# A change to a kernel

A Trainium2 kernel in Tile for eight cores. Each change is traced through the code before it is run; then its result is given, and at the end why.

## The inputs

From the reference program:

~~~python
D_MODEL = 1024
BATCH = 1
SEQ = 512
DEPTH = 1
D_MIX = D_MODEL
D_POOL = D_MIX // 2
D_CONV = D_MIX - D_POOL
POOL_WINDOWS = (2, 4, 8, 16)
N_POOL_GROUPS = len(POOL_WINDOWS)
POOL_GROUP_DIM = D_POOL // N_POOL_GROUPS
N_CONV_HEADS = 8
CONV_WIDTH = 3
D_IN_PROJ = D_POOL + 3 * D_CONV
N_EXPERTS = 32
TOP_K = 4
D_FF = D_MODEL
SWIGLU_LIMIT = 7.0
SWIGLU_ALPHA = 1.702
EXPERT_BLOCK = 128
PLE_DIM = 256
DEEPNORM_ALPHA = (2.0 * DEPTH) ** 0.25
DEEPNORM_BETA = (8.0 * DEPTH) ** -0.25
LN_EPS = 1e-5
kernel_name = "hybrid_pool_shortconv_moe_deepnorm"
_first_inputs = setup_float32
_narrow_inputs = setup_float32
~~~

The reference program's inputs, by name, type and shape, before any split over the cores:

~~~text
x: bfloat16 [1, 512, 1024]
p: bfloat16 [1, 1, 512, 256]
w_in: bfloat16 [1, 1024, 2048]
pool_mix: bfloat16 [1, 4, 128, 128]
pool_scale: bfloat16 [1, 512]
conv_w: bfloat16 [1, 3, 512]
w_out: bfloat16 [1, 1024, 1024]
ln1_g: bfloat16 [1, 1024]
ln1_b: bfloat16 [1, 1024]
router_w: bfloat16 [1, 1024, 32]
router_b: bfloat16 [1, 32]
w_gate_up: bfloat16 [1, 32, 1024, 2048]
b_gate_up: bfloat16 [1, 32, 2048]
w_down: bfloat16 [1, 32, 1024, 1024]
b_down: bfloat16 [1, 32, 1024]
ln2_g: bfloat16 [1, 1024]
ln2_b: bfloat16 [1, 1024]
ple_proj: bfloat16 [1, 256, 1024]
ple_gate_w: bfloat16 [1, 1024, 1024]
ple_gate_b: bfloat16 [1, 1024]
ln3_g: bfloat16 [1, 1024]
ln3_b: bfloat16 [1, 1024]
~~~

## The kernel

This version passes the check below.

~~~python
import numpy as np
import ml_dtypes
import concourse.bass as bass
import concourse.tile as tile
from concourse import mybir
BF = mybir.dt.bfloat16
F32 = mybir.dt.float32
ALU = mybir.AluOpType
ACTF = mybir.ActivationFunctionType
PSUM = bass.MemoryType.PSUM
SYNC = mybir.DependencyInfo(mybir.DependencyClass.Sync, mybir.DependencyReason.DATA)
AX = ("core_a", "core_b", "hbm")
ALPHA = 2.0 ** 0.25
S = 96
NE = 4
EPS = 1e-5
DEPTH = 5
NBX = 511 // S
def input_shard_spec():
    return {
        "w_gate_up": (None, AX, None, None),
        "b_gate_up": (None, AX, None),
        "w_down": (None, AX, None, None),
        "b_down": (None, AX, None),
    }
def _tables():
    bf = ml_dtypes.bfloat16
    ident = np.eye(128)
    t = np.arange(128)
    upper = (t[:, None] < t[None, :]).astype(np.float64)
    ones = np.ones((128, 128))
    sel = np.zeros((128, 4, 64))
    for p in range(128):
        for n in range(4):
            sel[p, n, n * 16 + p % 16] = 1.0
    avg = np.zeros((128, 128))
    for p in range(128):
        avg[p, p % 64] = 1.0 / 1024
        avg[p, p % 64 + 64] = 1.0 / 1024
    iota = np.broadcast_to(np.arange(S), (128, S))
    base = np.concatenate([ident, upper, ones, sel.reshape(128, 256), avg, iota], axis=1)
    pms = np.zeros((8, 128, 384))
    for r in range(8):
        w = (2, 4, 8, 16)[r // 2]
        pm = np.zeros((128, 3, 128))
        for tt in range(128):
            cnt = min(tt + 1, w)
            for k in range(w):
                if tt - k >= 0:
                    pm[tt - k, 0, tt] += 1.0 / cnt
                    pm[tt - k, 1, tt] += 1.0 / w
                else:
                    pm[tt - k + 128, 2, tt] += 1.0 / w
            pm[tt, 0, tt] -= 1.0
            pm[tt, 1, tt] -= 1.0
        pms[r] = pm.reshape(128, 384)
    return base.astype(bf), pms.astype(bf)
def kernel(tc, ins, outs):
    nc = tc.nc
    out = outs[0]
    cb_np, pm_np = _tables()
    cb_d = nc.inline_tensor(cb_np, name="cst_bf")
    pm_d = nc.inline_tensor(pm_np, name="cst_pool")
    x = ins["x"][0]
    w_in = ins["w_in"][0]
    w_out = ins["w_out"][0]
    wgu = ins["w_gate_up"][0]
    wdn = ins["w_down"][0]
    G8 = [list(range(8))]
    from contextlib import ExitStack
    with ExitStack() as st:
        wp = st.enter_context(tc.tile_pool(name="wring", bufs=12))
        cp = st.enter_context(tc.tile_pool(name="const", bufs=1))
        pp = st.enter_context(tc.tile_pool(name="psum", bufs=2, space=PSUM))
        recv1 = cp.tile([128, 4, 1024], BF, name="recv1")
        x1 = cp.tile([128, 2, 4, 512], BF, name="x1")
        gall = cp.tile([128, 4, 32], F32, name="gall")
        recv2 = cp.tile([128, 4, 1024], BF, name="recv2")
        every = cp.tile([128, 4, 1024], BF, name="every")
        cc = st.enter_context(tc.collective(
            replica_groups=G8, shared_outs=[recv1[:], x1[:], gall[:], recv2[:], every[:]], sems=8))
        sem = cc.sems
        pid = nc.partition_id()
        g = pid // 2
        chain = []
        def wdma(o, i):
            d = nc.sync.dma_start(out=o, in_=i)
            if len(chain) >= DEPTH:
                tc.add_manual_dep(d.ins, chain[-DEPTH].ins.name, SYNC, reason="throttle")
            chain.append(d)
            for _ in range(2 if len(chain) % 2 else 0):
                if pend:
                    nc.sync.dma_start(out=pend[0][0], in_=pend[0][1])
                    pend.pop(0)
            return d
        def after(i, *pre):
            for p_ in pre:
                tc.add_manual_dep(i.ins, p_.ins.name, SYNC, reason="order")
            return i
        stA = ExitStack()
        ap_ = stA.enter_context(tc.tile_pool(name="phaseA", bufs=1))
        xb = ap_.tile([128, 4, 1024], BF, name="xb")
        x_v = x.rearrange("(n p) d -> p n d", p=128)
        NCB = 768 + S
        cb = cp.tile([128, NCB], BF, name="cb")
        w_in_v = w_in.rearrange("(k p) (s c) -> p k s c", p=128, s=4)
        wi = {}
        for s_ in range(4):
            wi[s_] = ap_.tile([128, 8, 64], BF, name=f"wi{s_}")
        def wi_load(eng, s_):
            eng.dma_start(out=wi[s_][:], in_=w_in_v[:, :, s_, bass.ds(pid * 64, 64)])
        nc.scalar.dma_start(out=cb[:], in_=cb_d[:, :])
        nc.sync.dma_start(out=xb[:, 0:2], in_=x_v[:, 0:2])
        nc.sync.dma_start(out=xb[:, 2:4], in_=x_v[:, 2:4])
        wi_load(nc.scalar, 0)
        wi_load(nc.sync, 2)
        pm = ap_.tile([128, 3, 128], BF, name="pm")
        nc.scalar.dma_start(out=pm[:], in_=pm_d[bass.ds(pid, 1), :, :].squeeze(0).rearrange("p (i t) -> p i t", i=3))
        wi_load(nc.sync, 3)
        wi_load(nc.sync, 1)
        ident = cb[:, 0:128]
        upper = cb[:, 128:256]
        ones = cb[:, 256:384]
        vec1 = ap_.tile([4, 128], BF, name="vec1")
        cwv = ins["conv_w"][0][:, bass.ds(pid * 64, 64)]
        nc.gpsimd.dma_start(out=vec1[0:3, 0:64], in_=cwv)
        nc.gpsimd.dma_start(out=vec1[0:3, 64:128], in_=cwv)
        nc.gpsimd.dma_start(out=vec1[3:4, :], in_=ins["pool_scale"][:, bass.ds(g * 128, 128)])
        pmix = ap_.tile([64, 128], BF, name="pmix")
        nc.gpsimd.dma_start(out=pmix[:], in_=ins["pool_mix"][0].rearrange("g c d -> (g c) d")[bass.ds(pid * 64, 64), :])
        wo_p = ap_.tile([128, 1024], BF, name="wo_p")
        nc.sync.dma_start(out=wo_p[:], in_=w_out[bass.ds(g * 128, 128), :])
        wo_c = ap_.tile([128, 1024], BF, name="wo_c")
        for hh in range(2):
            nc.sync.dma_start(out=wo_c[64 * hh:64 * hh + 64, :], in_=w_out[bass.ds(pid * 64 + 512, 64), :])
        pend = []
        rw = ap_.tile([128, 8, 32], BF, name="rw")
        pend.append((rw[:], ins["router_w"][0].rearrange("(k p) e -> p k e", p=128)))
        vec = ap_.tile([80, 128], BF, name="vec")
        pend.append((vec[64:72, :], ins["ln1_g"][0].rearrange("(k c) -> k c", c=128)))
        pend.append((vec[72:80, :], ins["ln1_b"][0].rearrange("(k c) -> k c", c=128)))
        pend.append((vec[0:64, :], ins["b_gate_up"][0].rearrange("e (f c) -> (e f) c", c=128)))
        rb = ap_.tile([1, 32], BF, name="rb")
        pend.append((rb[:], ins["router_b"][:, :]))
        xo = cp.tile([128, 512], BF, name="xo")
        xo_v = x.rearrange("(n r j) d -> r n j d", n=4, r=8)
        for hh in range(2):
            pend.append((xo[64 * hh:64 * hh + 64, :], xo_v[bass.ds(pid, 1), :, :, 512 * hh:512 * hh + 512].squeeze(0)))
        bc = {}
        def bc_load(nm, pool=cp):
            t = pool.tile([128, 512], BF, name="bc_" + nm, bufs=1)
            bc[nm] = t
            return t[:], ins[nm][0].rearrange("(h f) -> h f", h=2).unsqueeze(1).to_broadcast([2, 64, 512])
        pend.append(bc_load("ln1_g"))
        pend.append(bc_load("ln1_b"))
        avgf = cp.tile([128, 128], F32, name="avgf")
        identf = cp.tile([128, 128], F32, name="identf")
        onesf = cp.tile([128, 64], F32, name="onesf")
        iota = cp.tile([128, S], F32, name="iota")
        mhalf = cp.tile([128, 1], F32, name="mhalf")
        nc.gpsimd.memset(onesf[:], 1.0)
        nc.gpsimd.memset(mhalf[:], -0.5)
        nc.gpsimd.tensor_copy(identf[:], ident)
        nc.gpsimd.tensor_copy(avgf[:], cb[:, 640:768])
        nc.gpsimd.tensor_scalar(iota[:], cb[:, 768:768 + S], -2000.0, None, ALU.add)
        gu_t, dn_t = {}, {}
        def load_gu(e, c):
            src = wgu[e].rearrange("(k p) (u f) -> p k u f", p=128, u=2)
            t = wp.tile([128, 8, 2, 256], BF, name="wch", tag="wch")
            gu_t[e, c] = t
            for u in range(2):
                for q in range(2):
                    wdma(t[:, 4 * q:4 * q + 4, u, :], src[:, 4 * q:4 * q + 4, u, 256 * c:256 * c + 256])
        def load_dn(e, d):
            src = wdn[e].rearrange("(f p) d -> p f d", p=128)
            t = wp.tile([128, 8, 512], BF, name="wch", tag="wch")
            dn_t[e, d] = t
            for q in range(4):
                wdma(t[:, 2 * q:2 * q + 2, :], src[:, 2 * q:2 * q + 2, 512 * d:512 * d + 512])
        for e in range(2):
            for c in range(4):
                load_gu(e, c)
            for d in range(2):
                load_dn(e, d)
        dumz = ap_.tile([128, 512], BF, name="dumz")
        nc.vector.memset(dumz[:], 0.0)
        wps = pp.tile([128, 512], F32, name="y", tag="y")
        for _ in range(8):
            nc.tensor.matmul(wps[:], dumz[:, 0:128], dumz[:], start=True, stop=True)
        xT = ap_.tile([128, 8, 514], BF, name="xT")
        nc.vector.memset(xT[:, :, 0:2], 0.0)
        for n in range(4):
            for q in range(2):
                ps = pp.tile([128, 4, 128], BF, name="tp", tag=("tp", "cmb")[q])
                for k in range(4):
                    kk = 4 * q + k
                    nc.tensor.transpose(ps[:, k, :], xb[:, n, 128 * kk:128 * kk + 128], ident)
                dst = xT[:, 4 * q:4 * q + 4, 2 + 128 * n:130 + 128 * n]
                if q == 0:
                    nc.vector.tensor_copy(dst, ps[:])
                else:
                    nc.scalar.copy(dst, ps[:])
        v_ps = pp.tile([128, 4, 64], F32, name="gu", tag="gu")
        for n in range(4):
            for k in range(8):
                vlast = nc.tensor.matmul(v_ps[:, n, :], xT[:, k, 2 + 128 * n:130 + 128 * n], wi[0][:, k, :], start=(k == 0), stop=(k == 7))
        ps = pp.tile([128, 4], BF, name="tp", tag="tp")
        after(nc.tensor.transpose(ps[:], vec1[:], ident[0:4, 0:4]), vlast)
        vc1 = ap_.tile([128, 4], F32, name="vc1")
        nc.vector.tensor_copy(vc1[:], ps[:])
        diag = ap_.tile([128, 3, 128], BF, name="diag")
        for q in range(3):
            nc.vector.tensor_scalar(diag[:, q, :], ident, vc1[:, q:q + 1], None, ALU.mult)
        v_sb = ap_.tile([128, 4, 64], BF, name="v_sb")
        nc.scalar.copy(v_sb[:], v_ps[:])
        def chan(dst, w, lo, cnt):
            for k in range(8):
                for hh in range(2):
                    nc.tensor.matmul(dst[64 * hh:64 * hh + 64, 0:cnt], w[:, k, :], xT[:, k, lo + 256 * hh:lo + 256 * hh + cnt], start=(k == 0), stop=(k == 7))
        c_ps = pp.tile([128, 258], F32, name="y", tag="y")
        chan(c_ps, wi[2], 0, 258)
        c_sb = ap_.tile([128, 258], F32, name="c_sb")
        nc.scalar.copy(c_sb[:], c_ps[:])
        d_ps = pp.tile([64, 4, 128], F32, name="cmb", tag="cmb")
        for n in range(4):
            nc.tensor.matmul(d_ps[:, n, :], v_sb[:, n, :], pm[:, min(n, 1), :], start=True, stop=(n == 0))
            if n:
                nc.tensor.matmul(d_ps[:, n, :], v_sb[:, n - 1, :], pm[:, 2, :], start=False, stop=True)
        vv_ps = pp.tile([128, 258], F32, name="y", tag="y")
        chan(vv_ps, wi[3], 0, 258)
        dT = ap_.tile([64, 4, 128], BF, name="dT")
        nc.scalar.copy(dT[:], d_ps[:])
        u_sb = ap_.tile([128, 258], BF, name="u_sb")
        nc.vector.tensor_mul(u_sb[:], vv_ps[:], c_sb[:])
        b_ps = pp.tile([128, 256], F32, name="gu", tag="gu")
        chan(b_ps, wi[1], 2, 256)
        yp_ps = pp.tile([128, 512], F32, name="cmb", tag="cmb")
        nc.tensor.matmul(yp_ps[:], pmix[:], dT[:].rearrange("c n t -> c (n t)"), start=True, stop=True)
        yP = ap_.tile([128, 512], BF, name="yP")
        nc.scalar.activation(yP[:], yp_ps[:], ACTF.Copy, scale=vc1[:, 3:4])
        cv_ps = pp.tile([128, 256], F32, name="tp", tag="tp")
        for k in range(3):
            nc.tensor.matmul(cv_ps[:], diag[:, k, :], u_sb[:, k:256 + k], start=(k == 0), stop=(k == 2))
        b_sb = ap_.tile([128, 256], F32, name="b_sb")
        nc.vector.tensor_copy(b_sb[:], b_ps[:])
        yC = ap_.tile([128, 256], BF, name="yC")
        nc.vector.tensor_mul(yC[:], cv_ps[:], b_sb[:])
        snd1 = ap_.tile([128, 2, 4, 512], BF, name="snd1")
        for d in range(2):
            sl = slice(512 * d, 512 * d + 512)
            for pr in range(2):
                two = []
                for hh in range(2):
                    n = pr + 2 * hh
                    ps = pp.tile([128, 512], F32, name="gu", tag=("gu", "y")[hh])
                    two.append((n, hh, ps))
                    nc.tensor.matmul(ps[:], yP[:, 128 * n:128 * n + 128], wo_p[:, sl], start=True, stop=False)
                for n, hh, ps in two:
                    nc.tensor.matmul(ps[:], yC[64 * hh:64 * hh + 64, 128 * pr:128 * pr + 128], wo_c[64 * hh:64 * hh + 64, sl], start=False, stop=True)
                for n, hh, ps in two:
                    if hh == 0:
                        nc.vector.tensor_copy(snd1[:, d, n, :], ps[:])
                    else:
                        nc.scalar.copy(snd1[:, d, n, :], ps[:])
            cc.remote_dma_broadcast_einops(recv1[:, :, sl], snd1[:, d], remote_sem=sem[d], rearrange="R (S j) n f -> S (R j) n f")
            cc.wait_inc(sem[d], 16, acquire=[recv1[:, :, sl]])
        ps = pp.tile([128, 80], BF, name="tp", tag="tp")
        nc.tensor.transpose(ps[:], vec[:], ident[0:80, 0:80])
        vcol = cp.tile([128, 80], F32, name="vcol")
        nc.vector.tensor_copy(vcol[:], ps[:])
        rwg = ap_.tile([128, 8, 32], F32, name="rwg")
        nc.vector.tensor_tensor(rwg[:], rw[:], vcol[:, 64:72].unsqueeze(2).to_broadcast([128, 8, 32]), ALU.mult)
        rwb = ap_.tile([128, 8, 32], F32, name="rwb")
        nc.vector.tensor_tensor(rwb[:], rw[:], vcol[:, 72:80].unsqueeze(2).to_broadcast([128, 8, 32]), ALU.mult)
        rbf = ap_.tile([1, 32], F32, name="rbf")
        nc.vector.tensor_copy(rbf[:], rb[:])
        cps = pp.tile([64, 2, 32], F32, name="tp", tag="tp")
        for k in range(8):
            nc.tensor.matmul(cps[:, 0, :], onesf[:, 0:64], rwg[:, k, :], start=(k == 0), stop=(k == 7))
        for k in range(8):
            nc.tensor.matmul(cps[:, 1, :], onesf[:, 0:64], rwb[:, k, :], start=(k == 0), stop=False)
        nc.tensor.matmul(cps[:, 1, :], onesf[0:1, 0:64], rbf[:], start=False, stop=True)
        c10 = ap_.tile([64, 2, 32], F32, name="c10")
        nc.vector.tensor_copy(c10[:], cps[:])
        dum = ap_.tile([64, 1], F32, name="dum")
        nc.scalar.activation(dum[:], c10[:, 0, 0:1], ACTF.Exp)
        def gather_own(recv):
            zp = pp.tile([128, 512], F32, name="cmb", tag="cmb")
            for hh in range(2):
                for n in range(4):
                    nc.tensor.matmul(zp[64 * hh:64 * hh + 64, :], cb[:, 384 + 64 * n:448 + 64 * n], recv[:, n, 512 * hh:512 * hh + 512], start=(n == 0), stop=(n == 3))
            return zp
        def zbuf(pool, nm):
            z = pool.tile([128, 513], F32, name=nm, bufs=1)
            nc.gpsimd.memset(z[:, 512:513], float(np.sqrt(512 * EPS)))
            return z
        def ln(pool, z, s2, gb, bb, outs_):
            nc.vector.tensor_scalar(s2[:, 2:3], s2[:, 0:1], -1.0, None, ALU.mult)
            sq = pool.tile([128, 513], BF, name="sq", tag="sq", bufs=1)
            nc.scalar.activation(sq[:], z[:], ACTF.Square, accum_out=s2[:, 1:2])
            mp = pp.tile([128, 3], F32, name="tp", tag="tp")
            mp_i = nc.tensor.matmul(mp[:], avgf[:], s2[:], start=True, stop=True)
            var = pool.tile([128, 1], F32, name="var", tag="var")
            nc.vector.tensor_scalar(var[:], mp[:, 0:1], mp[:, 2:3], mp[:, 1:2], ALU.mult, ALU.add)
            rstd = pool.tile([128, 1], F32, name="rstd", tag="rstd")
            nc.gpsimd.tensor_tensor(rstd[:], var[:], mhalf[:], ALU.pow)
            zg = pool.tile([128, 512], F32, name="zg", tag="zg", bufs=1)
            nc.vector.scalar_tensor_tensor(zg[:], z[:, 0:512], mp[:, 0:1], gb[:], ALU.subtract, ALU.mult)
            for o, cols in outs_:
                nc.vector.scalar_tensor_tensor(o[:, cols], zg[:, cols], rstd[:], bb[:, cols], ALU.mult, ALU.add)
            return mp, rstd, zg, mp_i
        lo, hi, full = slice(0, 256), slice(256, 512), slice(0, 512)
        def warm(cnt):
            wps = pp.tile([128, 512], F32, name="gu", tag="gu")
            for _ in range(cnt):
                nc.tensor.matmul(wps[:], cb[:, 0:128], cb[:, 0:512], start=True, stop=True)
        z = zbuf(ap_, "z")
        warm(8)
        zp = gather_own(recv1)
        s2 = cp.tile([128, 3], F32, name="s2a")
        nc.vector.scalar_tensor_tensor(z[:, 0:512], xo[:], ALPHA, zp[:], ALU.mult, ALU.add, accum_out=s2[:, 0:1])
        zT = []
        for q in range(2):
            ztp = pp.tile([128, 2, 128], F32, name="y", tag="y")
            for j in range(2):
                jj = 2 * q + j
                nc.tensor.transpose(ztp[:, j, :], z[:, 128 * jj:128 * jj + 128], identf[:])
            zTq = ap_.tile([128, 2, 128], F32, name=f"zT{q}")
            zT.append(zTq)
            nc.vector.tensor_copy(zTq[:], ztp[:])
        x1b = ap_.tile([128, 512], BF, name="x1b")
        x1f = cp.tile([128, 512], F32, name="x1f")
        ms, rstd, zg, _ = ln(ap_, z, s2, bc["ln1_g"], bc["ln1_b"], [])
        lp = pp.tile([64, 32], F32, name="gu", tag="gu")
        order = [0, 1, 4, 5, 2, 3, 6, 7]
        for k in order:
            nc.tensor.matmul(lp[:], zT[k % 4 // 2][:, k % 2, 64 * (k // 4):64 * (k // 4) + 64], rwg[:, k, :], start=(k == 0), stop=(k == 7))
        t1 = ap_.tile([64, 32], F32, name="t1")
        nc.vector.scalar_tensor_tensor(t1[:], c10[:, 0, :], ms[0:64, 2:3], lp[:], ALU.mult, ALU.add)
        lg = ap_.tile([64, 32], F32, name="lg")
        nc.vector.scalar_tensor_tensor(lg[:], t1[:], rstd[0:64, :], c10[:, 1, :], ALU.mult, ALU.add)
        mx = ap_.tile([64, 8], F32, name="mx")
        nc.vector.max(mx[:], lg[:])
        nm = ap_.tile([64, 1], F32, name="nm")
        nm_i = nc.vector.tensor_scalar(nm[:], mx[:, 0:1], -1.0, None, ALU.mult)
        ex = ap_.tile([64, 32], F32, name="ex")
        nc.scalar.activation(ex[:], lg[:], ACTF.Exp, bias=nm[:])
        dum2 = ap_.tile([64, 1], F32, name="dum2")
        nc.scalar.activation(dum2[:], ex[:, 0:1], ACTF.Sigmoid)
        after(nc.vector.scalar_tensor_tensor(x1b[:], zg[:], rstd[:], bc["ln1_b"][:], ALU.mult, ALU.add), nm_i)
        ssum = ap_.tile([64, 1], F32, name="ssum")
        exm = ap_.tile([64, 32], F32, name="exm")
        nc.vector.scalar_tensor_tensor(exm[:], lg[:], mx[:, 3:4], ex[:], ALU.is_ge, ALU.mult, accum_out=ssum[:])
        rs = ap_.tile([64, 1], F32, name="rs")
        nc.vector.reciprocal(rs[:], ssum[:])
        gown = ap_.tile([64, 32], F32, name="gown")
        gown_i = nc.vector.tensor_scalar(gown[:], exm[:], rs[:], None, ALU.mult)
        cc.remote_dma_broadcast_einops(gall[:], gown[:], remote_sem=sem[3], repeat="R (n j) f -> S (R j) n f", sizes={"n": 4})
        cc.remote_dma_broadcast_einops(x1[:], x1b[:], remote_sem=sem[2], repeat="R (h n j) f -> S (R j) h n f", sizes={"n": 4, "h": 2})
        cc.wait_inc(sem[3], 16, acquire=[gall[:]])
        cc.wait_inc(sem[2], 16, acquire=[x1[:]])
        vpid = nc.vector.partition_id()
        gl = cp.tile([128, 4, NE], F32, name="gl")
        nc.vector.tensor_copy(gl[:], gall[:, :, bass.ds(vpid * NE, NE)])
        ml = cp.tile([128, 4, NE], BF, name="ml")
        nc.vector.tensor_scalar(ml[:], gl[:], 0.0, None, ALU.is_gt)
        po_ps = pp.tile([128, 4, NE], F32, name="y", tag="y")
        for n in range(4):
            for i in range(n):
                nc.tensor.matmul(po_ps[:, n, :], ones, ml[:, i, :], start=(i == 0), stop=False)
            nc.tensor.matmul(po_ps[:, n, :], upper, ml[:, n, :], start=(n == 0), stop=True)
        tot_ps = pp.tile([128, NE], F32, name="gu", tag="gu")
        for n in range(4):
            po_last = nc.tensor.matmul(tot_ps[:], ones, ml[:, n, :], start=(n == 0), stop=(n == 3))
        wps = pp.tile([128, 512], F32, name="cmb", tag="cmb")
        for _ in range(5):
            after(nc.tensor.matmul(wps[:], cb[:, 0:128], cb[:, 0:512], start=True, stop=True), po_last)
        pm_ = cp.tile([128, 4, NE], F32, name="pm_")
        nc.vector.scalar_tensor_tensor(pm_[:], ml[:], -2000.0, po_ps[:], ALU.mult, ALU.add)
        Sd = cp.tile([128, NE, 4, S], BF, name="Sd")
        Gt = cp.tile([128, NE, 512], BF, name="Gt")
        def mk_Sd(dst, pos, *pre):
            after(nc.vector.tensor_tensor(dst, iota[:].unsqueeze(1).to_broadcast([128, 4, S]),
                                          pos.to_broadcast([128, 4, S]), ALU.is_equal), *pre)
        def mk_Gt(src, g_, dst, *pre):
            Sg = sp.tile([128, 4, S + 1], BF, name="Sg", tag="Sg")
            after(nc.vector.tensor_tensor(Sg[:, :, 0:S], src, g_.to_broadcast([128, 4, S]), ALU.mult), *pre)
            nc.vector.tensor_copy(Sg[:, :, S:S + 1], g_)
            ps = pp.tile([128, 4, 128], BF, name="tp", tag="tp")
            for n in range(4):
                nc.tensor.transpose(ps[0:S + 1, n, :], Sg[:, n, :], ident)
            nc.scalar.copy(dst[0:S + 1].rearrange("p (n t) -> p n t", n=4), ps[0:S + 1])
        mk_Sd(Sd[:, 0], pm_[:, :, 0:1])
        over = cp.tile([1, 2], F32, name="over")
        flag = cp.tile([1, 1], mybir.dt.int32, name="flag")
        thr = cp.tile([1, NBX], F32, name="thr")
        nc.gpsimd.tensor_scalar(thr[:], iota[0:1, 1:1 + NBX], 2000.0, float(S), ALU.add, ALU.mult)
        nc.vector.tensor_reduce(over[:, 0:1], tot_ps[0:1, :], mybir.AxisListType.X, ALU.max)
        hits = cp.tile([1, NBX], F32, name="hits")
        nc.vector.tensor_scalar(hits[:], thr[:], over[:, 0:1], 0.0, ALU.is_lt, ALU.add, accum_out=over[:, 1:2])
        nc.vector.tensor_copy(flag[:], over[:, 1:2])
        after(nc.vector.scalar_tensor_tensor(x1f[:], zg[:], rstd[:], bc["ln1_b"][:], ALU.mult, ALU.add), gown_i)
        stA.close()
        sp = st.enter_context(tc.tile_pool(name="phaseB", bufs=2, reuse_waits="tile"))
        ysb = sp.tile([128, NE, 1024], BF, name="ysb", bufs=1)
        nc.gpsimd.dma_start(out=ysb[S:S + 1, :, :], in_=ins["b_down"][:, :, :])
        for nm in ("ln2_g", "ln2_b", "ln3_g", "ln3_b"):
            o_, i_ = bc_load(nm, sp)
            nc.gpsimd.dma_start(out=o_, in_=i_)
        pgb = cp.tile([1, 1024], BF, name="pgb")
        nc.gpsimd.dma_start(out=pgb[:], in_=ins["ple_gate_b"][:, :])
        pown = cp.tile([64, 256], BF, name="pown")
        nc.gpsimd.dma_start(out=pown[:], in_=ins["p"][0, 0].rearrange("(n r j) d -> r n j d", n=4, r=8)[bass.ds(pid, 1)].squeeze(0))
        acc = sp.tile([128, 2, 4, 512], BF, name="acc", bufs=1)
        snd2 = sp.tile([128, 2, 4, 512], BF, name="snd2", bufs=1)
        nc.gpsimd.memset(acc[:], 0.0)
        def gather(src):
            xbT = sp.tile([128, 8, S], BF, name="xbT", tag="xbT")
            for q in range(2):
                ps = pp.tile([128, 4, S], F32, name="gu", tag="gu")
                for k in range(4):
                    for n in range(4):
                        nc.tensor.matmul(ps[:, k, :], x1[:, q, n, 128 * k:128 * k + 128], src[:, n, :], start=(n == 0), stop=(n == 3))
                if q == 0:
                    nc.scalar.copy(xbT[:, 0:4, :], ps[:])
                else:
                    ev = nc.vector.tensor_copy(xbT[:, 4:8, :], ps[:])
            return xbT, ev
        def swiglu(bias, c, wt, xbT, hT):
            bias = bias[:].rearrange("p (u f) -> p u f", u=2)
            ps = pp.tile([128, 2, 2, S], F32, name="gu", tag="gu")
            for u in range(2):
                for f in range(2):
                    for k in range(8):
                        nc.tensor.matmul(ps[:, u, f, :], wt[:, k, u, 128 * f:128 * f + 128], xbT[:, k, :], start=(k == 0), stop=(k == 7))
            tb = sp.tile([128, 2, 2, S], BF, name="tb", tag="tb")
            nc.vector.tensor_tensor(tb[:], ps[:], bias[:, :, 2 * c:2 * c + 2].unsqueeze(3).to_broadcast([128, 2, 2, S]), ALU.add)
            gt = sp.tile([128, 2, S], BF, name="gt", tag="gt")
            nc.vector.tensor_scalar(gt[:], tb[:, 0], 7.0, None, ALU.min)
            sg = sp.tile([128, 2, S], BF, name="sg", tag="sg")
            nc.scalar.activation(sg[:], gt[:], ACTF.Sigmoid, scale=1.702)
            ut = sp.tile([128, 2, S], BF, name="ut", tag="ut")
            nc.vector.tensor_scalar(ut[:], tb[:, 1], 7.0, -7.0, ALU.min, ALU.max)
            nc.vector.tensor_mul(gt[:], gt[:], sg[:])
            nc.vector.scalar_tensor_tensor(hT[:, 2 * c:2 * c + 2, :], ut[:], 1.0, gt[:], ALU.add, ALU.mult)
        def down(hT, wt, dst):
            ps = pp.tile([128, 512], F32, name="y", tag="y")
            for f in range(8):
                nc.tensor.matmul(ps[0:S, :], hT[:, f, :], wt[:, f, :], start=(f == 0), stop=(f == 7))
            nc.scalar.copy(dst, ps[0:S, :])
        def overflow():
            rv = nc.values_load(flag[:], min_val=0, max_val=NBX, skip_runtime_bounds_check_because="a sum of NBX comparisons")
            with tc.If(rv != 0):
                pos2 = sp.tile([128, 4, NE], F32, name="pos2", bufs=1)
                nc.vector.tensor_copy(pos2[:], pm_[:])
                with tc.For_i(0, rv, 1):
                    nc.vector.tensor_scalar(pos2[:], pos2[:], float(-S), None, ALU.add)
                    stg = snd2[:].rearrange("p d n f -> p (d n f)")
                    with tc.For_i(0, NE, 1) as e:
                        one = bass.ds(e, 1)
                        pe = sp.tile([128, 4, 1], F32, name="pe", bufs=1)
                        nc.vector.tensor_copy(pe[:], pos2[:, :, one])
                        ge = sp.tile([128, 4, 1], F32, name="ge", bufs=1)
                        nc.vector.tensor_copy(ge[:], gl[:, :, one])
                        be = sp.tile([128, 16], F32, name="be", bufs=1)
                        nc.vector.tensor_copy(be[:], vcol[:, bass.ds(16 * e, 16)])
                        Sd2 = sp.tile([128, 4, S], BF, name="Sd2", bufs=1)
                        Gt2 = sp.tile([128, 512], BF, name="Gt2", bufs=1)
                        y2 = sp.tile([128, 1024], BF, name="y2", bufs=1)
                        mk_Sd(Sd2[:], pe[:])
                        mk_Gt(Sd2[:], ge[:], Gt2)
                        xbT, _ = gather(Sd2)
                        hT = sp.tile([128, 8, S], BF, name="hT", tag="hT")
                        src = wgu[one].squeeze(0).rearrange("(k p) (u f) -> p k u f", p=128, u=2)
                        gus = stg.rearrange("p (k u f) -> p k u f", k=8, u=2)
                        for c in range(4):
                            for u in range(2):
                                nc.gpsimd.dma_start(out=gus[:, :, u, :], in_=src[:, :, u, 256 * c:256 * c + 256])
                            swiglu(be, c, gus, xbT, hT)
                        dns = stg.rearrange("p (f d) -> p f d", f=8)
                        for d in range(2):
                            nc.gpsimd.dma_start(out=dns, in_=wdn[one].squeeze(0).rearrange("(f p) d -> p f d", p=128)[:, :, 512 * d:512 * d + 512])
                            down(hT, dns, y2[0:S, 512 * d:512 * d + 512])
                            for n in range(4):
                                ps = pp.tile([128, 512], F32, name="cmb", tag="cmb")
                                nc.tensor.matmul(ps[:], Gt2[0:S, 128 * n:128 * n + 128], y2[0:S, 512 * d:512 * d + 512], start=True, stop=True)
                                nc.vector.tensor_add(acc[:, d, n, :], ps[:], acc[:, d, n, :])
        def load_pg(q, *pre):
            t = wp.tile([128, 4, 1024], BF, name="wch", tag="wch")
            pg_t.append(t)
            for qq in range(2):
                after(wdma(t[:, 2 * qq:2 * qq + 2, :], pg_v[:, 4 * q + 2 * qq:4 * q + 2 * qq + 2, :]), *pre)
        def combine(es, d):
            sl = slice(512 * d, 512 * d + 512)
            last = es[-1] == NE - 1
            for n in range(4):
                ps = pp.tile([128, 512], F32, name="cmb", tag=("gu", "cmb")[n % 2] if last else "cmb")
                seq = [(Gt[0:S + 1, ee, 128 * n:128 * n + 128], ysb[0:S + 1, ee, sl]) for ee in es]
                if last and n % 2 == 0:
                    seq.insert(0, (ident, acc[:, d, n, :]))
                for i, (a_, b_) in enumerate(seq):
                    nc.tensor.matmul(ps[:], a_, b_, start=(i == 0), stop=(i == len(seq) - 1))
                if not last:
                    i_ = nc.vector.tensor_add(acc[:, d, n, :], ps[:], acc[:, d, n, :])
                elif n % 2 == 0:
                    i_ = nc.scalar.copy(snd2[:, d, n, :], ps[:])
                else:
                    i_ = nc.vector.tensor_add(snd2[:, d, n, :], ps[:], acc[:, d, n, :])
            return i_
        xbT, ev = gather(Sd[:, 0])
        for e in range(NE):
            hT = sp.tile([128, 8, S], BF, name="hT", tag="hT")
            if e < NE - 1:
                mk_Sd(Sd[:, e + 1], pm_[:, :, e + 1:e + 2], ev)
            mk_Gt(Sd[:, e], gl[:, :, e:e + 1], Gt[:, e], ev)
            for c in range(4):
                swiglu(vcol[:, 16 * e:16 * e + 16], c, gu_t[e, c], xbT, hT)
                if e == 3 and c < 2:
                    combine((0, 1, 2), c)
            if e < NE - 1:
                xbT, ev = gather(Sd[:, e + 1])
            for d in range(2):
                down(hT, dn_t[e, d], ysb[0:S, e, 512 * d:512 * d + 512])
                if e < NE - 1:
                    continue
                i_ = combine((3,), d)
                sl = slice(512 * d, 512 * d + 512)
                cc.remote_dma_broadcast_einops(recv2[:, :, sl], snd2[:, d], remote_sem=sem[4 + d], rearrange="R (S j) n f -> S (R j) n f")
                cc.wait_inc(sem[4 + d], 16, acquire=[recv2[:, :, sl]])
            if e == 0:
                overflow()
                for e in range(2, NE):
                    for c in range(4):
                        load_gu(e, c)
                    for d in range(2):
                        load_dn(e, d)
                pg_t = []
                pg_v = ins["ple_gate_w"][0].rearrange("(k p) d -> p k d", p=128)
                plep = wp.tile([128, 2, 1024], BF, name="wch", tag="wch")
                wdma(plep[:], ins["ple_proj"][0].rearrange("(k p) d -> p k d", p=128))
        load_pg(0)
        load_pg(1, i_)
        ps = pp.tile([128, 2, 64], BF, name="tp", tag="tp")
        for k in range(2):
            nc.tensor.transpose(ps[:, k, :], pown[:, 128 * k:128 * k + 128], ident[0:64, 0:64])
        pT = cp.tile([128, 2, 64], BF, name="pT")
        nc.vector.tensor_copy(pT[:], ps[:])
        ps = pp.tile([128, 512], F32, name="gu", tag="gu")
        for k in range(2):
            for hh in range(2):
                nc.tensor.matmul(ps[64 * hh:64 * hh + 64, :], pT[:, k, :], plep[:, k, 512 * hh:512 * hh + 512], start=(k == 0), stop=(k == 1))
        ple = sp.tile([128, 512], BF, name="ple", bufs=1)
        nc.vector.tensor_copy(ple[:], ps[:])
        gps = pp.tile([128, 512], F32, name="gu", tag="gu")
        for hh in range(2):
            nc.tensor.matmul(gps[64 * hh:64 * hh + 64, :], ones[0:1, 0:64], pgb[0:1, 512 * hh:512 * hh + 512], start=True, stop=False)
        z2 = zbuf(sp, "z2")
        zp = gather_own(recv2)
        s2b = sp.tile([128, 3], F32, name="s2b", bufs=1)
        nc.vector.scalar_tensor_tensor(z2[:, 0:512], x1f[:], ALPHA, zp[:], ALU.mult, ALU.add, accum_out=s2b[:, 0:1])
        x2b = sp.tile([128, 512], BF, name="x2b", bufs=1)
        x2f = sp.tile([128, 512], F32, name="x2f", bufs=1)
        *_, mp_i = ln(sp, z2, s2b, bc["ln2_g"], bc["ln2_b"], [(x2b, lo), (x2b, hi), (x2f, full)])
        wps = pp.tile([128, 512], F32, name="y", tag="y")
        for _ in range(6):
            after(nc.tensor.matmul(wps[:], cb[:, 0:128], cb[:, 0:512], start=True, stop=True), mp_i)
        x2T = sp.tile([128, 4, 128], BF, name="x2T", bufs=1)
        for q in range(2):
            ps = pp.tile([128, 2, 128], BF, name="tp", tag="tp")
            for j in range(2):
                jj = 2 * q + j
                nc.tensor.transpose(ps[:, j, :], x2b[:, 128 * jj:128 * jj + 128], ident)
            nc.scalar.copy(x2T[:, 2 * q:2 * q + 2, :], ps[:])
        order = [0, 1, 4, 5, 2, 3, 6, 7]
        for k in order:
            for hh in range(2):
                nc.tensor.matmul(gps[64 * hh:64 * hh + 64, :], x2T[:, k % 4, 64 * (k // 4):64 * (k // 4) + 64], pg_t[k // 4][:, k % 4, 512 * hh:512 * hh + 512], start=False, stop=(k == 7))
        sgm = sp.tile([128, 512], F32, name="sgm", bufs=1)
        for cols in (lo, hi):
            nc.scalar.activation(sgm[:, cols], gps[:, cols], ACTF.Sigmoid)
            nc.vector.tensor_mul(sgm[:, cols], sgm[:, cols], ple[:, cols])
        w3 = zbuf(sp, "w3")
        s2c = sp.tile([128, 3], F32, name="s2c", bufs=1)
        nc.vector.scalar_tensor_tensor(w3[:, 0:512], x2f[:], ALPHA, sgm[:], ALU.mult, ALU.add, accum_out=s2c[:, 0:1])
        o = sp.tile([128, 512], BF, name="o", bufs=1)
        ln(sp, w3, s2c, bc["ln3_g"], bc["ln3_b"], [(o, full)])
        o_v = out[0].rearrange("(n p) d -> p n d", p=128)
        for hh in range(2):
            sl = slice(512 * hh, 512 * hh + 512)
            cc.remote_dma_broadcast_einops(every[:, :, sl], o[64 * hh:64 * hh + 64, :], remote_sem=sem[6 + hh], repeat="R (n j) f -> S (R j) n f", sizes={"n": 4})
            cc.wait_inc(sem[6 + hh], 16, acquire=[every[:, :, sl]])
            (nc.sync, nc.scalar)[hh].dma_start(out=o_v[:, :, sl], in_=every[:, :, sl])
~~~

## The check

Each version is built for the chip and then run in the instruction-level simulator with its race detector on. The run must end, and the outputs must be finite and agree with the reference within bounds. A version can fail by a data race, a semaphore race, a deadlock, NaN or inf, wrong values, a read of memory that it has not written, or a refusal by the build. The simulator fills memory that was never written with NaN and refuses most reads of bytes that still belong to an earlier tile. Tile gives a tile its slot at its first write; tiles of one tag take their slots in the order in which the code first writes them, while other ready work may be reordered; a deadlock over slots is found when the kernel is built.

## Change 1, to the kernel above

~~~diff
--- before.py
+++ after.py
@@ -38,7 +38,7 @@
         avg[p, p % 64] = 1.0 / 1024
         avg[p, p % 64 + 64] = 1.0 / 1024
     iota = np.broadcast_to(np.arange(S), (128, S))
-    base = np.concatenate([ident, upper, ones, sel.reshape(128, 256), avg, iota], axis=1)
+    base = np.concatenate([upper, ones, sel.reshape(128, 256), avg, iota], axis=1)
     pms = np.zeros((8, 128, 384))
     for r in range(8):
         w = (2, 4, 8, 16)[r // 2]
@@ -54,11 +54,12 @@
             pm[tt, 0, tt] -= 1.0
             pm[tt, 1, tt] -= 1.0
         pms[r] = pm.reshape(128, 384)
-    return base.astype(bf), pms.astype(bf)
+    return ident.astype(bf), base.astype(bf), pms.astype(bf)
 def kernel(tc, ins, outs):
     nc = tc.nc
     out = outs[0]
-    cb_np, pm_np = _tables()
+    id_np, cb_np, pm_np = _tables()
+    id_d = nc.inline_tensor(id_np, name="cst_id")
     cb_d = nc.inline_tensor(cb_np, name="cst_bf")
     pm_d = nc.inline_tensor(pm_np, name="cst_pool")
     x = ins["x"][0]
@@ -78,16 +79,18 @@
         recv2 = cp.tile([128, 4, 1024], BF, name="recv2")
         every = cp.tile([128, 4, 1024], BF, name="every")
         cc = st.enter_context(tc.collective(
-            replica_groups=G8, shared_outs=[recv1[:], x1[:], gall[:], recv2[:], every[:]], sems=8))
+            replica_groups=G8, shared_outs=[recv1[:], x1[:], gall[:], recv2[:], every[:]], sems=9))
         sem = cc.sems
         pid = nc.partition_id()
         g = pid // 2
-        chain = []
+        chain, gate = [], []
         def wdma(o, i):
             d = nc.sync.dma_start(out=o, in_=i)
             if len(chain) >= DEPTH:
                 tc.add_manual_dep(d.ins, chain[-DEPTH].ins.name, SYNC, reason="throttle")
             chain.append(d)
+            if gate:
+                after(d, gate.pop())
             for _ in range(2 if len(chain) % 2 else 0):
                 if pend:
                     nc.sync.dma_start(out=pend[0][0], in_=pend[0][1])
@@ -101,7 +104,8 @@
         ap_ = stA.enter_context(tc.tile_pool(name="phaseA", bufs=1))
         xb = ap_.tile([128, 4, 1024], BF, name="xb")
         x_v = x.rearrange("(n p) d -> p n d", p=128)
-        NCB = 768 + S
+        NCB = 640 + S
+        ident_t = cp.tile([128, 128], BF, name="ident")
         cb = cp.tile([128, NCB], BF, name="cb")
         w_in_v = w_in.rearrange("(k p) (s c) -> p k s c", p=128, s=4)
         wi = {}
@@ -109,7 +113,7 @@
             wi[s_] = ap_.tile([128, 8, 64], BF, name=f"wi{s_}")
         def wi_load(eng, s_):
             eng.dma_start(out=wi[s_][:], in_=w_in_v[:, :, s_, bass.ds(pid * 64, 64)])
-        nc.scalar.dma_start(out=cb[:], in_=cb_d[:, :])
+        nc.scalar.dma_start(out=ident_t[:], in_=id_d[:, :])
         nc.sync.dma_start(out=xb[:, 0:2], in_=x_v[:, 0:2])
         nc.sync.dma_start(out=xb[:, 2:4], in_=x_v[:, 2:4])
         wi_load(nc.scalar, 0)
@@ -118,9 +122,9 @@
         nc.scalar.dma_start(out=pm[:], in_=pm_d[bass.ds(pid, 1), :, :].squeeze(0).rearrange("p (i t) -> p i t", i=3))
         wi_load(nc.sync, 3)
         wi_load(nc.sync, 1)
-        ident = cb[:, 0:128]
-        upper = cb[:, 128:256]
-        ones = cb[:, 256:384]
+        ident = ident_t[:]
+        upper = cb[:, 0:128]
+        ones = cb[:, 128:256]
         vec1 = ap_.tile([4, 128], BF, name="vec1")
         cwv = ins["conv_w"][0][:, bass.ds(pid * 64, 64)]
         nc.gpsimd.dma_start(out=vec1[0:3, 0:64], in_=cwv)
@@ -133,26 +137,48 @@
         wo_c = ap_.tile([128, 1024], BF, name="wo_c")
         for hh in range(2):
             nc.sync.dma_start(out=wo_c[64 * hh:64 * hh + 64, :], in_=w_out[bass.ds(pid * 64 + 512, 64), :])
-        pend = []
+        pend = [(cb[:], cb_d[:, :])]
         rw = ap_.tile([128, 8, 32], BF, name="rw")
         pend.append((rw[:], ins["router_w"][0].rearrange("(k p) e -> p k e", p=128)))
-        vec = ap_.tile([80, 128], BF, name="vec")
-        pend.append((vec[64:72, :], ins["ln1_g"][0].rearrange("(k c) -> k c", c=128)))
-        pend.append((vec[72:80, :], ins["ln1_b"][0].rearrange("(k c) -> k c", c=128)))
+        vec = ap_.tile([112, 128], BF, name="vec")
+        lnp = ("ln1_g", "ln1_b", "ln2_g", "ln2_b", "ln3_g", "ln3_b")
+        for i, nm in enumerate(lnp[:2]):
+            pend.append((vec[64 + 8 * i:72 + 8 * i, :], ins[nm][0].rearrange("(k c) -> k c", c=128)))
         pend.append((vec[0:64, :], ins["b_gate_up"][0].rearrange("e (f c) -> (e f) c", c=128)))
+        for i, nm in enumerate(lnp[2:], 2):
+            pend.append((vec[64 + 8 * i:72 + 8 * i, :], ins[nm][0].rearrange("(k c) -> k c", c=128)))
         rb = ap_.tile([1, 32], BF, name="rb")
         pend.append((rb[:], ins["router_b"][:, :]))
         xo = cp.tile([128, 512], BF, name="xo")
         xo_v = x.rearrange("(n r j) d -> r n j d", n=4, r=8)
         for hh in range(2):
             pend.append((xo[64 * hh:64 * hh + 64, :], xo_v[bass.ds(pid, 1), :, :, 512 * hh:512 * hh + 512].squeeze(0)))
-        bc = {}
-        def bc_load(nm, pool=cp):
-            t = pool.tile([128, 512], BF, name="bc_" + nm, bufs=1)
-            bc[nm] = t
-            return t[:], ins[nm][0].rearrange("(h f) -> h f", h=2).unsqueeze(1).to_broadcast([2, 64, 512])
-        pend.append(bc_load("ln1_g"))
-        pend.append(bc_load("ln1_b"))
+        gu_t, dn_t = {}, {}
+        def load_gu(e, c):
+            src = wgu[e].rearrange("(k p) (u f) -> p k u f", p=128, u=2)
+            t = wp.tile([128, 8, 2, 256], BF, name="wch", tag="wch")
+            gu_t[e, c] = t
+            for u in range(2):
+                for q in range(2):
+                    yield wdma(t[:, 4 * q:4 * q + 4, u, :], src[:, 4 * q:4 * q + 4, u, 256 * c:256 * c + 256])
+        def load_dn(e, d):
+            src = wdn[e].rearrange("(f p) d -> p f d", p=128)
+            t = wp.tile([128, 8, 512], BF, name="wch", tag="wch")
+            dn_t[e, d] = t
+            for q in range(4):
+                yield wdma(t[:, 2 * q:2 * q + 2, :], src[:, 2 * q:2 * q + 2, 512 * d:512 * d + 512])
+        def stream():
+            for e in range(2):
+                for c in range(4):
+                    yield from load_gu(e, c)
+                for d in range(2):
+                    yield from load_dn(e, d)
+        feed = stream()
+        def pieces(cnt, *pre):
+            gate.extend(pre)
+            for _ in range(cnt):
+                next(feed, None)
+        pieces(8)
         avgf = cp.tile([128, 128], F32, name="avgf")
         identf = cp.tile([128, 128], F32, name="identf")
         onesf = cp.tile([128, 64], F32, name="onesf")
@@ -161,27 +187,8 @@
         nc.gpsimd.memset(onesf[:], 1.0)
         nc.gpsimd.memset(mhalf[:], -0.5)
         nc.gpsimd.tensor_copy(identf[:], ident)
-        nc.gpsimd.tensor_copy(avgf[:], cb[:, 640:768])
-        nc.gpsimd.tensor_scalar(iota[:], cb[:, 768:768 + S], -2000.0, None, ALU.add)
-        gu_t, dn_t = {}, {}
-        def load_gu(e, c):
-            src = wgu[e].rearrange("(k p) (u f) -> p k u f", p=128, u=2)
-            t = wp.tile([128, 8, 2, 256], BF, name="wch", tag="wch")
-            gu_t[e, c] = t
-            for u in range(2):
-                for q in range(2):
-                    wdma(t[:, 4 * q:4 * q + 4, u, :], src[:, 4 * q:4 * q + 4, u, 256 * c:256 * c + 256])
-        def load_dn(e, d):
-            src = wdn[e].rearrange("(f p) d -> p f d", p=128)
-            t = wp.tile([128, 8, 512], BF, name="wch", tag="wch")
-            dn_t[e, d] = t
-            for q in range(4):
-                wdma(t[:, 2 * q:2 * q + 2, :], src[:, 2 * q:2 * q + 2, 512 * d:512 * d + 512])
-        for e in range(2):
-            for c in range(4):
-                load_gu(e, c)
-            for d in range(2):
-                load_dn(e, d)
+        nc.gpsimd.tensor_copy(avgf[:], cb[:, 512:640])
+        nc.gpsimd.tensor_scalar(iota[:], cb[:, 640:640 + S], -2000.0, None, ALU.add)
         dumz = ap_.tile([128, 512], BF, name="dumz")
         nc.vector.memset(dumz[:], 0.0)
         wps = pp.tile([128, 512], F32, name="y", tag="y")
@@ -259,13 +266,14 @@
                     nc.tensor.matmul(ps[:], yC[64 * hh:64 * hh + 64, 128 * pr:128 * pr + 128], wo_c[64 * hh:64 * hh + 64, sl], start=False, stop=True)
                 for n, hh, ps in two:
                     if hh == 0:
-                        nc.vector.tensor_copy(snd1[:, d, n, :], ps[:])
+                        ev = nc.vector.tensor_copy(snd1[:, d, n, :], ps[:])
                     else:
                         nc.scalar.copy(snd1[:, d, n, :], ps[:])
             cc.remote_dma_broadcast_einops(recv1[:, :, sl], snd1[:, d], remote_sem=sem[d], rearrange="R (S j) n f -> S (R j) n f")
             cc.wait_inc(sem[d], 16, acquire=[recv1[:, :, sl]])
+            pieces((1, 10)[d], ev)
         ps = pp.tile([128, 80], BF, name="tp", tag="tp")
-        nc.tensor.transpose(ps[:], vec[:], ident[0:80, 0:80])
+        nc.tensor.transpose(ps[:], vec[0:80, :], ident[0:80, 0:80])
         vcol = cp.tile([128, 80], F32, name="vcol")
         nc.vector.tensor_copy(vcol[:], ps[:])
         rwg = ap_.tile([128, 8, 32], F32, name="rwg")
@@ -282,13 +290,28 @@
         nc.tensor.matmul(cps[:, 1, :], onesf[0:1, 0:64], rbf[:], start=False, stop=True)
         c10 = ap_.tile([64, 2, 32], F32, name="c10")
         nc.vector.tensor_copy(c10[:], cps[:])
+        bc = {}
+        for i, nm in enumerate(lnp):
+            t = cp.tile([128, 512], BF, name="bc_" + nm)
+            ps = pp.tile([128, 4, 128], F32, name="bcp", tag=("tp", "cmb")[i % 2])
+            for c in range(4):
+                for hh in range(2):
+                    k = 64 + 8 * i + 4 * hh + c
+                    nc.tensor.matmul(ps[64 * hh:64 * hh + 64, c, :], ident[0:112, k:k + 1].to_broadcast([112, 64]), vec[:], start=True, stop=True)
+            if i % 2:
+                nc.vector.tensor_copy(t[:], ps[:].rearrange("p c f -> p (c f)"))
+            else:
+                nc.scalar.copy(t[:], ps[:].rearrange("p c f -> p (c f)"))
+            bc[nm] = t
         dum = ap_.tile([64, 1], F32, name="dum")
         nc.scalar.activation(dum[:], c10[:, 0, 0:1], ACTF.Exp)
-        def gather_own(recv):
+        def gather_own(recv, between=None):
             zp = pp.tile([128, 512], F32, name="cmb", tag="cmb")
             for hh in range(2):
+                if hh and between:
+                    between()
                 for n in range(4):
-                    nc.tensor.matmul(zp[64 * hh:64 * hh + 64, :], cb[:, 384 + 64 * n:448 + 64 * n], recv[:, n, 512 * hh:512 * hh + 512], start=(n == 0), stop=(n == 3))
+                    nc.tensor.matmul(zp[64 * hh:64 * hh + 64, :], cb[:, 256 + 64 * n:320 + 64 * n], recv[:, n, 512 * hh:512 * hh + 512], start=(n == 0), stop=(n == 3))
             return zp
         def zbuf(pool, nm):
             z = pool.tile([128, 513], F32, name=nm, bufs=1)
@@ -310,10 +333,10 @@
                 nc.vector.scalar_tensor_tensor(o[:, cols], zg[:, cols], rstd[:], bb[:, cols], ALU.mult, ALU.add)
             return mp, rstd, zg, mp_i
         lo, hi, full = slice(0, 256), slice(256, 512), slice(0, 512)
-        def warm(cnt):
-            wps = pp.tile([128, 512], F32, name="gu", tag="gu")
+        def warm(cnt, *pre):
+            wps = pp.tile([128, 512], F32, name="y", tag="y")
             for _ in range(cnt):
-                nc.tensor.matmul(wps[:], cb[:, 0:128], cb[:, 0:512], start=True, stop=True)
+                after(nc.tensor.matmul(wps[:], cb[:, 0:128], cb[:, 0:512], start=True, stop=True), *pre)
         z = zbuf(ap_, "z")
         warm(8)
         zp = gather_own(recv1)
@@ -334,7 +357,8 @@
         lp = pp.tile([64, 32], F32, name="gu", tag="gu")
         order = [0, 1, 4, 5, 2, 3, 6, 7]
         for k in order:
-            nc.tensor.matmul(lp[:], zT[k % 4 // 2][:, k % 2, 64 * (k // 4):64 * (k // 4) + 64], rwg[:, k, :], start=(k == 0), stop=(k == 7))
+            lg_i = nc.tensor.matmul(lp[:], zT[k % 4 // 2][:, k % 2, 64 * (k // 4):64 * (k // 4) + 64], rwg[:, k, :], start=(k == 0), stop=(k == 7))
+        warm(12, lg_i)
         t1 = ap_.tile([64, 32], F32, name="t1")
         nc.vector.scalar_tensor_tensor(t1[:], c10[:, 0, :], ms[0:64, 2:3], lp[:], ALU.mult, ALU.add)
         lg = ap_.tile([64, 32], F32, name="lg")
@@ -356,9 +380,12 @@
         gown = ap_.tile([64, 32], F32, name="gown")
         gown_i = nc.vector.tensor_scalar(gown[:], exm[:], rs[:], None, ALU.mult)
         cc.remote_dma_broadcast_einops(gall[:], gown[:], remote_sem=sem[3], repeat="R (n j) f -> S (R j) n f", sizes={"n": 4})
-        cc.remote_dma_broadcast_einops(x1[:], x1b[:], remote_sem=sem[2], repeat="R (h n j) f -> S (R j) h n f", sizes={"n": 4, "h": 2})
+        for h, sm in enumerate((sem[2], sem[8])):
+            cc.remote_dma_broadcast_einops(x1[:, h], x1b[64 * h:64 * h + 64, :], remote_sem=sm, repeat="R (n j) f -> S (R j) n f", sizes={"n": 4})
         cc.wait_inc(sem[3], 16, acquire=[gall[:]])
-        cc.wait_inc(sem[2], 16, acquire=[x1[:]])
+        for h, sm in enumerate((sem[2], sem[8])):
+            cc.wait_inc(sm, 16, acquire=[x1[:, h]])
+        pieces(100, gown_i)
         vpid = nc.vector.partition_id()
         gl = cp.tile([128, 4, NE], F32, name="gl")
         nc.vector.tensor_copy(gl[:], gall[:, :, bass.ds(vpid * NE, NE)])
@@ -404,9 +431,6 @@
         sp = st.enter_context(tc.tile_pool(name="phaseB", bufs=2, reuse_waits="tile"))
         ysb = sp.tile([128, NE, 1024], BF, name="ysb", bufs=1)
         nc.gpsimd.dma_start(out=ysb[S:S + 1, :, :], in_=ins["b_down"][:, :, :])
-        for nm in ("ln2_g", "ln2_b", "ln3_g", "ln3_b"):
-            o_, i_ = bc_load(nm, sp)
-            nc.gpsimd.dma_start(out=o_, in_=i_)
         pgb = cp.tile([1, 1024], BF, name="pgb")
         nc.gpsimd.dma_start(out=pgb[:], in_=ins["ple_gate_b"][:, :])
         pown = cp.tile([64, 256], BF, name="pown")
@@ -531,9 +555,9 @@
                 overflow()
                 for e in range(2, NE):
                     for c in range(4):
-                        load_gu(e, c)
+                        list(load_gu(e, c))
                     for d in range(2):
-                        load_dn(e, d)
+                        list(load_dn(e, d))
                 pg_t = []
                 pg_v = ins["ple_gate_w"][0].rearrange("(k p) d -> p k d", p=128)
                 plep = wp.tile([128, 2, 1024], BF, name="wch", tag="wch")
@@ -555,7 +579,7 @@
         for hh in range(2):
             nc.tensor.matmul(gps[64 * hh:64 * hh + 64, :], ones[0:1, 0:64], pgb[0:1, 512 * hh:512 * hh + 512], start=True, stop=False)
         z2 = zbuf(sp, "z2")
-        zp = gather_own(recv2)
+        zp = gather_own(recv2, lambda: warm(6))
         s2b = sp.tile([128, 3], F32, name="s2b", bufs=1)
         nc.vector.scalar_tensor_tensor(z2[:, 0:512], x1f[:], ALPHA, zp[:], ALU.mult, ALU.add, accum_out=s2b[:, 0:1])
         x2b = sp.tile([128, 512], BF, name="x2b", bufs=1)
~~~

### Trace

1. Hunks in order.
- `_tables` drops `ident` from `base` and returns it apart; `id_d` is new, and `NCB` becomes 640 + 96 = 736.
- `sems=9`; `gate` joins `wdma`.
- `ident_t` is loaded on the scalar queue, and `cb` moves to the head of `pend`. The `upper`/`ones`/selector/avg/iota columns shift by 128.
- `vec` grows to 112 rows; six LN vectors go through `pend`.
- The weight loaders become generators fed by `pieces`.
- `bc` is now made by matmul in tags "tp" and "cmb", in pool `cp`.
- `warm` moves from "gu" to "y"; new `warm(12, lg_i)` and `warm(6)`.
- The x1 broadcast splits over `sem[2]` and `sem[8]`. The gpsimd `bc_load` calls go, and the later loads are wrapped in `list(...)`.

2. Column offsets. Upper is 0:128, ones 128:256, sel 256:512, avg 512:640, iota 640:736. The code reads `cb[:, 0:128]`, `cb[:, 128:256]`, `256 + 64 * n` up to 512, `cb[:, 512:640]` and `cb[:, 640:640 + S]`. All agree. Warm matmuls read `cb[:, 0:512]`, inside 736.

3. Is every `pend` load issued, and before its reader in program order? The entries are cb, rw, ln1_g, ln1_b, b_gate_up, ln2_g, ln2_b, ln3_g, ln3_b, rb, xo0, xo1: twelve. `wdma` pops two when `len(chain)` is odd. `pieces(8)` makes lengths 1..8, so 1, 3, 5, 7 pop eight, ending with ln3_g. cb leaves at length 1, ahead of the `avgf` and `iota` reads. `pieces(1, ev)` makes length 9 and pops ln3_b and rb. `pieces(10, ev)` makes 10..19, and 11 pops xo0 and xo1. The readers of `vec`, `rb` and `xo` all come after the d loop. Tile draws the dependencies from these accesses.

4. Does the generator deliver every weight tile? Twelve tiles of four pieces give 48. 8 + 1 + 10 = 19 are consumed, and `pieces(100, gown_i)` drains the other 29, with `next(feed, None)` absorbing the excess. `gu_t` and `dn_t` for e = 0, 1 are therefore filled before the expert loop. Twelve "wch" slots hold twelve tiles, so none of them waits. Later loads go through `list(...)`, so their bodies do run. `gate` receives at most one entry per call and the next `wdma` pops it, so nothing stale remains for expert 2. `after` is defined before the first call of `wdma`.

5. Can a gated DMA on the sync queue block its own predecessor? The first gate waits for the `ev` of the d = 0 `snd1` copy; that copy needs xb, wi, wo_p and wo_c, all issued earlier in the code. Behind the gate sit ln3_b, rb and, after the second gate, xo. These serve only code after the second `ev`. The last gate waits for `gown_i`, whose inputs (xo, vec, rw, rb) were issued at chain length 11 or before. Every edge points backwards in the code, so no cycle forms.

6. The `bc` matmuls. `ident[0:112, k:k + 1].to_broadcast([112, 64])` is stationary with K = 112, M = 64; `vec[:]` is moving with N = 128. The output is 64 partitions × 128 fp32. First trip: i = 0, c = 0, hh = 0, k = 64. Middle: i = 2, hh = 1, c = 1, k = 85. Last: i = 5, hh = 1, c = 3, k = 111, inside both 112 and 128. The result is row k on 64 partitions, and row 64 + 8i + 4hh + c is vector elements 512hh + 128c onward, which is the old `(h f)` broadcast layout. Multiplying by 1 and adding zeros is exact for bf16.
Could an unwritten row bring 0 × NaN? Rows 0..63 come from b_gate_up (4 × 16), and 64..111 from six loads of eight. All are written.

7. Do the repeated `start=True` calls in one bank spoil earlier columns? The Trainium skill's PSUM page says that `first_mm` clears bits, not data. Each of the eight outputs is a single closed matmul, so nothing accumulates after a clear. [128,4,128] fp32 is 2 KiB, exactly one bank. The evacuation covers the whole bank by one engine after all eight, and Tile serializes bank access.

8. Stationary step 0: matmul reads SBUF with dim 0 as partition and a later step of zero, and it is an ordinary element step. The Trainium skill's TensorE page gives the fast-weight-load step range as -1,023 to 1,024, which includes 0, and in any case 64 columns do not trigger that mode.

9. Tag orders. For "y": `warm(8)`, ztp0, ztp1, `warm(12)`, po_ps. ztp0 and ztp1 are released by their copies to zT, which the lp matmuls need anyway, so the warm tile gated on `lg_i` finds a slot and po_ps follows. At the end: the last `down` tiles, `warm(6)`, then the `mp_i`-gated tile. `warm(6)` sits between the two zp halves but writes another bank, while zp's halves use disjoint quadrants. "tp" and "cmb" tiles of `bc` are freed by their copies before zp and mp need slots. Nothing circular.

10. x1 split. `x1b[64 * h:64 * h + 64, :]` has 4 × 16 rows; `(R j)` is 8 × 16 = 128; the target `x1[:, h]` is [128, 4, 512]. Old partition order `(h n j)` puts h at 64h, so placement is the same. The rearrangement matches the printed `every` broadcast. `sem[8]` is the ninth of nine; each semaphore has one broadcast and one wait of 16, so no other increment can meet that wait. Both halves are acquired, and `gather` reads q = 0 and 1.

11. Space. `cp` gains four `bc` tiles (+4096 B); `ident_t` (+256) cancels cb's 1728 → 1472. Phase B loses 4096, so its total is unchanged. Phase A must then not exceed phase B. Padded to 32 B, phase A: inputs and constants through dumz 19520; xT 8224; vc1 through yC 6496; snd1 8192; rwg through dum 2464; z, zT, x1b 5152; ln tiles 3168; router tiles 800. Sum 54016. Phase B: ysb/acc/snd2 24576; ring tiles 11584; overflow tiles 4032; tail tiles with the ln set 15648. Sum 55840. Phase A stays below, so the peak does not grow.

12. Removed block. The gpsimd `bc_load` calls had only tile-tracked waits; `bc["ln2_g"]` and its fellows are now [128,512] bf16 in `cp`, written by vector or scalar before `ln` reads them, and never freed. The two-bank reads are one PSUM input each, so they are legal. `vec[0:80, :]` keeps the transposed bias shape [128,80].

13. Weighing. The riskiest new access is the broadcast-stationary matmul over all 112 rows of `vec`, closed by the ln3_b pop at chain length 9 in `pieces((1, 10)[d], ev)`. Next is `sem[8]`, closed by `sems=9`. No fault stands, so the forecast is that the version passes.

Verdict before the run: it passes the check (chance of passing: 88 in 100).

### Result

The version passed the check.

## Why change 1 passed

A near version read memory that it had not written, or went out of bounds:

~~~text
concourse.bass_interp.WorkerFailure: Worker process crashed during simulation: 1 (exit code 1), 2 (exit code 1), 3 (exit code 1), 4 (exit code 1), 5 (exit code 1), 6 (exit code 1), 7 (exit code 1), 8 (exit code 1)
Worker 1 raised RuntimeError: Attempt to read data for sbuf tensor cb_123 (id: 13) accessed memory that's uninitialized
(The other workers' errors are in this exception's `raised`, and on stderr.)
~~~

From that version to this one:

~~~diff
--- before.py
+++ after.py
@@ -154,14 +154,4 @@
         for hh in range(2):
             pend.append((xo[64 * hh:64 * hh + 64, :], xo_v[bass.ds(pid, 1), :, :, 512 * hh:512 * hh + 512].squeeze(0)))
-        avgf = cp.tile([128, 128], F32, name="avgf")
-        identf = cp.tile([128, 128], F32, name="identf")
-        onesf = cp.tile([128, 64], F32, name="onesf")
-        iota = cp.tile([128, S], F32, name="iota")
-        mhalf = cp.tile([128, 1], F32, name="mhalf")
-        nc.gpsimd.memset(onesf[:], 1.0)
-        nc.gpsimd.memset(mhalf[:], -0.5)
-        nc.gpsimd.tensor_copy(identf[:], ident)
-        nc.gpsimd.tensor_copy(avgf[:], cb[:, 512:640])
-        nc.gpsimd.tensor_scalar(iota[:], cb[:, 640:640 + S], -2000.0, None, ALU.add)
         gu_t, dn_t = {}, {}
         def load_gu(e, c):
@@ -190,4 +180,14 @@
                 next(feed, None)
         pieces(8)
+        avgf = cp.tile([128, 128], F32, name="avgf")
+        identf = cp.tile([128, 128], F32, name="identf")
+        onesf = cp.tile([128, 64], F32, name="onesf")
+        iota = cp.tile([128, S], F32, name="iota")
+        mhalf = cp.tile([128, 1], F32, name="mhalf")
+        nc.gpsimd.memset(onesf[:], 1.0)
+        nc.gpsimd.memset(mhalf[:], -0.5)
+        nc.gpsimd.tensor_copy(identf[:], ident)
+        nc.gpsimd.tensor_copy(avgf[:], cb[:, 512:640])
+        nc.gpsimd.tensor_scalar(iota[:], cb[:, 640:640 + S], -2000.0, None, ALU.add)
         dumz = ap_.tile([128, 512], BF, name="dumz")
         nc.vector.memset(dumz[:], 0.0)
~~~

The riskiest move is taking the constant load off the scalar queue and into `pend = [(cb[:], cb_d[:, :])]`. A `pend` entry is issued only inside `wdma`, when `len(chain) % 2` is odd, so `cb` is unwritten until the first weight piece is asked for. The line that keeps it right is `pieces(8)`. Its first `next(feed, None)` runs `wdma`, brings the chain to length 1 and issues `cb` and `rw`.

In this version `nc.gpsimd.tensor_copy(avgf[:], cb[:, 512:640])` and the `iota` line stand after that call, so Tile sees a write of `cb` before the reads and makes them wait.

The near version differs only in having that block of memsets and copies before `pieces(8)`. There the two Pool reads are traced before any write of `cb`. Nothing orders them behind the later load, and the run stops with "sbuf tensor cb_123 ... accessed memory that's uninitialized"; the message does not name the reader, which is likely the `avgf` copy. `identf` was safe in both, since `ident_t` is loaded by its own scalar DMA.

The rule, from the code and the message: a read depends only on writes that the program has already issued.

The trace in hindsight. Step 3 decided it: "cb leaves at length 1, ahead of the `avgf` and `iota` reads" is the very order that the near version breaks. Its pop count recounts: twelve entries, eight by length 8, two at 9, two at 11.

Step 5 holds: of the inputs that it lists for `gown_i`, xo is issued last, at chain length 11. Step 12 is false in "The two-bank reads": each `bc` copy reads a tile of exactly one bank, as step 7 counts; its conclusion that the copies are legal stands. Step 4's 8 + 1 + 10 = 19 and 29 left of 48 hold.

Step 13 ranked the 112-row `vec` read first and left the `cb` order unnamed, though step 3 had closed it. The pass settles the doubts on the split semaphores, the broadcast stationary operand and the slot order for the simulator; on a chip, not run.

To carry over. When a load moves into a list that a later helper call drains, find the call that issues it and check that every reader of the tile stands after that call in the code.
